# A change to a kernel

A Trainium2 kernel in raw Bass. Each change is traced through the code before it is run; then its result is given, and at the end why.

## The inputs

From the reference program:

~~~python
D_MODEL = 1024
BATCH = 1
SEQ = 1024
DEPTH = 1
DEC_BATCH = 8
DEC_SEQ = 16
PAST_LEN = 1024
CHUNK = 64
ML_HEADS = 4
ML_DH = D_MODEL // ML_HEADS
ML_W = ML_HEADS * ML_DH
CONV_CH = D_MODEL
CONV_W = 31
CONV_BUF = CONV_W - 1
XA_HEADS = 4
XA_DH = D_MODEL // XA_HEADS
XA_W = XA_HEADS * XA_DH
MEM_LEN = 256
N_BRANCH = 3
BRANCH_W = 1024
D_FF = -(-8 * D_MODEL // (3 * 256)) * 256
IN_SIZES = (ML_W, ML_W, ML_W, ML_W, ML_HEADS, ML_HEADS, 2 * CONV_CH, XA_W, N_BRANCH * D_MODEL)
N_IN = sum(IN_SIZES)
IN_SPLITS = tuple(int(s) for s in np.cumsum(IN_SIZES)[:-1])
RMS_EPS = 1e-6
LN_EPS = 1e-5
kernel_name = "hybrid_mlstm_conformer_memxattn_stream_step"
_drawn_inputs = setup_inputs
def setup_inputs(seed: int = 0) -> dict:
    key = jax.random.key(seed)
    ks = jax.random.split(key, 32)
    nrm = lambda k, shape, s: jax.random.normal(k, shape, jnp.float32) * s
    gain = lambda k, shape: 1.0 + 0.05 * jax.random.normal(k, shape, jnp.float32)
    f_bias = jnp.linspace(3.0, 6.0, ML_HEADS, dtype=jnp.float32)[None, :] + nrm(ks[0], (DEPTH, ML_HEADS), 0.1)
    i_bias = nrm(ks[1], (DEPTH, ML_HEADS), 0.1)
    return {
        "x_prompt": nrm(ks[2], (BATCH, SEQ, D_MODEL), 1.0),
        "x_sample": nrm(ks[3], (DEC_BATCH, DEC_SEQ, D_MODEL), 1.0),
        "mem_prompt": nrm(ks[4], (BATCH, MEM_LEN, D_MODEL), 1.0),
        "state_mlstm_c": nrm(ks[5], (DEPTH, DEC_BATCH, ML_HEADS, ML_DH, ML_DH), ML_DH ** -0.5),
        "state_mlstm_n": nrm(ks[6], (DEPTH, DEC_BATCH, ML_HEADS, ML_DH), 0.1),
        "state_mlstm_m": nrm(ks[7], (DEPTH, DEC_BATCH, ML_HEADS), 0.5),
        "state_conv": nrm(ks[8], (DEPTH, DEC_BATCH, CONV_BUF, CONV_CH), 0.5),
        "cache_mem_k": nrm(ks[9], (DEPTH, DEC_BATCH, MEM_LEN, XA_HEADS, XA_DH), 1.0),
        "cache_mem_v": nrm(ks[10], (DEPTH, DEC_BATCH, MEM_LEN, XA_HEADS, XA_DH), 1.0),
        "norm_mix_pre": gain(ks[11], (DEPTH, D_MODEL)),
        "norm_mix_post": gain(ks[12], (DEPTH, D_MODEL)),
        "norm_ffn_pre": gain(ks[13], (DEPTH, D_MODEL)),
        "norm_ffn_post": gain(ks[14], (DEPTH, D_MODEL)),
        "w_in": nrm(ks[15], (DEPTH, D_MODEL, N_IN), D_MODEL ** -0.5),
        "b_gate": jnp.concatenate([i_bias, f_bias], axis=-1),
        "mlstm_head_norm": gain(ks[16], (DEPTH, ML_W)),
        "conv_w": nrm(ks[17], (DEPTH, CONV_W, CONV_CH), CONV_W ** -0.5),
        "conv_b": nrm(ks[18], (DEPTH, CONV_CH), 0.02),
        "conv_ln_g": gain(ks[19], (DEPTH, CONV_CH)),
        "conv_ln_b": nrm(ks[20], (DEPTH, CONV_CH), 0.02),
        "mem_norm": gain(ks[21], (DEPTH, D_MODEL)),
        "w_mem_kv": nrm(ks[22], (DEPTH, D_MODEL, 2 * XA_W), D_MODEL ** -0.5),
        "w_branch": nrm(ks[23], (DEPTH, N_BRANCH, BRANCH_W, D_MODEL), BRANCH_W ** -0.5),
        "w_out": nrm(ks[24], (DEPTH, D_MODEL, D_MODEL), D_MODEL ** -0.5),
        "w_ffn_in": nrm(ks[25], (DEPTH, D_MODEL, 2 * D_FF), D_MODEL ** -0.5),
        "w_ffn_out": nrm(ks[26], (DEPTH, D_FF, D_MODEL), D_FF ** -0.5),
    }
def setup_inputs(seed=0):
    import zlib
    import numpy as np
    out = dict(_drawn_inputs(seed))
    spreads = {}
    factors = {'conv_ln_b': 4.655}
    for name, (base, spread) in spreads.items():
        noise = np.random.default_rng([zlib.crc32(name.encode()), seed]).standard_normal(out[name].shape)
        drawn = base * np.exp(spread * noise) if base else spread * noise
        out[name] = __import__('jax').numpy.asarray(drawn.astype(out[name].dtype))
    for name, factor in factors.items():
        out[name] = (out[name] * factor).astype(out[name].dtype)
    return out
~~~

## The kernel

This version passes the check below. Parts that the changes do not touch are left out, as marked.

~~~python
from contextlib import ExitStack
import concourse.bass as bass
from concourse import mybir
F32 = mybir.dt.float32
F32R = mybir.dt.float32r
ACT = mybir.ActivationFunctionType
ALU = mybir.AluOpType
AX_X = mybir.AxisListType.X
P = 128
D = 1024
KT = D // P
SEQ = 1024
NB, TS = 8, 16
NTOK = SEQ + NB * TS
NT = NTOK // P
NPT = SEQ // P
TC = NTOK // 3
H, DH = 4, 256
# ... lines 19 to 38 left out
class Steps:
    def __init__(self, eng, sem):
        self.eng, self.sem, self.base, self.n = eng, sem, 0, 0
    def mark(self, ins):
        ins.then_inc(self.sem, 1)
        self.n += 1
    def wait(self, back=0):
        self.eng.wait_ge(self.sem, self.base + self.n - back)
# ... lines 47 to 56 left out
def hybrid_step(nc, a, o):
    ctx = ExitStack()
    with ctx:
        def sb(name, shape, dt=F32, scope=ctx):
            return scope.enter_context(nc.sbuf_tensor(name, shape, dt))
        def sem(name):
            return ctx.enter_context(nc.semaphore(name))
# ... lines 64 to 66 left out
        ident = sb("ident", [P, P])
# ... lines 68 to 87 left out
        x_in = sb("x_in", [P, 2, D], F32, s_norm)
        sq = sb("sq", [P, D], F32, s_norm)
        x_s = sb("x_s", [P, 2, D], F32, s_norm)
# ... lines 91 to 96 left out
        hist_in = stage[0:4 * CB, :, 0:D]
# ... lines 98 to 126 left out
        q_in, k_in = sb("q_in", [P, 2, KT, P], F32, s_ml), sb("k_in", [P, 2, KT, P], F32, s_ml)
        v_in, o_in = sb("v_in", [P, KT, P], F32, s_ml), sb("o_in", [P, KT, P], F32, s_ml)
        v1 = sb("v1", [P, H, E1], F32, s_ml)
        oy = sb("oy", [P, 2, H, DH], F32, s_ml)
        kw = sb("kw", [P, H, DH], F32, s_ml)
        decay = sb("decay", [P, H, P], F32, s_ml)
        sT = sb("sT", [P, H, P], F32, s_ml)
        num = sb("num", [P, H, E1], F32, s_ml)
        C_T = sb("C_T", [P, H, 2, E1], F32, s_ml)
        y_T = sb("y_T", [P, 2, 4, P], F32, s_ml)
        den, rden, ssq, hr0, hr, hs = (sb(n, [P, H], F32, s_ml) for n in ("den", "rden", "ssq", "hr0", "hr", "hs"))
        qm = sb("qm", [P, 2, NB * (P + TS)], F32, s_ml)
        Cb_T = sb("Cb_T", [P, 2, 2, E1], F32, s_ml)
        v_own = sb("v_own", [P, 2, DH], F32, s_ml)
        n_in = y_T[0:NB * H, 0, 0:2].rearrange("p k c -> p (k c)")
        n_T = sb("n_T", [P, 2, NB * H], F32, s_ml)
        n_cols = sb("n_cols", [P, KT], F32, s_ml)
        n_row = o_in[0:KT, 0]
        keep8 = sb("keep8", [NB, H], F32, s_ml)
        s_ml.close()
        s_ff = ExitStack()
        m_hi, m_lo = sb("m_hi", [P, KT, TC], F32R, s_ff), sb("m_lo", [P, KT, TC], F32R, s_ff)
        mix_in = sb("mix_in", [P, KT, TC], F32, s_ff)
        x2 = sb("x2", [P, 3, D], F32, s_ff)
        nat = sb("nat", [P, 3, D], F32, s_ff)
        post = sb("post", [P, 2, D], F32, s_ff)
        ff_tmp = sb("ff_tmp", [P, 4, TC], F32, s_ff)
        n_ss, n_v, n_r = (sb(n, [P, 9], F32, s_ff) for n in ("n_ss", "n_v", "n_r"))
        oT, th = ff_tmp[:, 0:2], ff_tmp[:, 2:4]
        n_junk = ff_tmp[:].rearrange("p a n -> p (a n)")[:, 0:D]
        nT = u_tail[:].rearrange("p k n -> p (k n)")[:, 0:D].rearrange("p (n k c) -> p n k c", n=2, k=4)
        s_ff.close()
        s_xa = ExitStack()
        xq_in = sb("xq_in", [P, 2, KT, P], F32, s_xa)
        mk_T, mv = sb("mk_T", [P, KT, MEM], F32, s_xa), sb("mv", [P, 2, D], F32, s_xa)
# ... lines 162 to 169 stand in the diff
        gate_in = sb("gate_in", [P, 2, NTOK], F32, s_br)
        part_out = sb("part_out", [P, 2, NTOK], F32, s_br)
        s_ln = ExitStack()
        cT = sb("cT", [P, KT, NTOK], F32, s_ln)
        ln_x = sb("ln_x", [P, KT, TC], F32, s_ln)
        ln_r = sb("ln_r", [P, TC], F32, s_ln)
        s_ln.close()
        prev_in = sb("prev_in", [P, 2, NTOK], F32, s_br)
        s_br.close()
        proj_d = nc.dram_tensor("proj_d", (NPROJ, P, NTOK), F32, kind="Internal").ap()
        conv_d = nc.dram_tensor("conv_d", (KT, P, NTOK), F32, kind="Internal").ap()
        kvT_d = nc.dram_tensor("kvT_d", (2 * KT, P, MEM), F32, kind="Internal").ap()
        part_d = nc.dram_tensor("part_d", (KT, P, NTOK), F32, kind="Internal").ap()
        early_sems = ExitStack()
        early = []
        def early_sem(name):
            early.append(early_sems.enter_context(nc.semaphore(name)))
            return early[-1]
        def clear_early(eng):
            eng.sem_clear(range(min(x.num for x in early), max(x.num for x in early) + 1))
        w_loaded = [sem(f"w_loaded{s}") for s in range(RAW)]
        w_hi_done, w_lo_done, w_used = sem("w_hi_done"), sem("w_lo_done"), sem("w_used")
        phase_done = sem("phase_done")
        act_steps, dve_steps, pool_steps = sem("act_steps"), sem("dve_steps"), sem("pool_steps")
        st = {}
        w_in_v = a["w_in"][0].rearrange("(k p) c -> p k c", p=P)
        w_kv_v = a["w_mem_kv"][0].rearrange("(k p) c -> p k c", p=P)
        w_br_v = a["w_branch"][0].rearrange("b (k p) c -> b p k c", p=P)
        w_out_v = a["w_out"][0].rearrange("(k p) c -> p k c", p=P)
        w_fi_v = a["w_ffn_in"][0].rearrange("(k p) c -> p k c", p=P)
        w_fo_v = a["w_ffn_out"][0].rearrange("(z k p) c -> z p k c", p=P, k=FK)
        def load_w(sp, u, s, src, kt=KT):
            if not isinstance(u, int) or u >= RAW:
                sp.wait_ge(w_lo_done, u - RAW + 1)
# ... lines 204 to 226 left out
        wif_lo_done = sem("wif_lo_done")
        vec_loaded, tap_loaded, hist_loaded, wif_loaded = (early_sem(n) for n in ("vec_loaded", "tap_loaded", "hist_loaded", "wif_loaded"))
        consts_ready, vec_T, vec_copied, hist_Tr = (early_sem(n) for n in ("consts_ready", "vec_T", "vec_copied", "hist_Tr"))
        wif_zero, wif_hi_done = sem("wif_zero"), sem("wif_hi_done")
# ... lines 231 to 260 left out
        def pool_norm(pool):
# ... lines 262 to 266 left out
            for t, v in ((ident[:], 0.0), (sel[:], 0.0), (later[:], 0.0), (own[:], 1.0), (minus_half[:], -0.5), (ln_eps[:], LN_EPS)):
                steps.mark(nc.gpsimd.memset(t, v))
            steps.wait()
            steps.mark(nc.gpsimd.affine_select(out=ident[:], in_=ident[:], compare_op=ALU.not_equal, fill=1.0, base=0,
# ... lines 271 to 345 left out
        def pe_norm(pe):
            pe.wait_ge(consts_ready, 1)
            pe.wait_ge(vec_loaded, 7 * 16)
            nc.tensor.transpose(PS[:, 5, 0:7 * KT], vec_in[:], ident[0:7 * KT, 0:7 * KT])
            pe.wait_ge(tap_loaded, 16)
            for g in range(2):
                last = nc.tensor.transpose(PS[:, 5, 64 + 124 * g:188 + 124 * g], tap_in[:, g], ident[0:124, 0:124])
            last.then_inc(vec_T, 1)
            pe.wait_ge(hist_loaded, 16)
            for n, bank in enumerate((6, 7, 4, 5)):
                if bank == 5:
                    pe.wait_ge(vec_copied, 1)
                for q in range(4):
                    k = 4 * (n % 2) + q
                    last = nc.tensor.transpose(PS[:, bank, 120 * q:120 * (q + 1)], hist_in[:, n // 2, k * P:(k + 1) * P], ident[0:120, 0:120])
                last.then_inc(hist_Tr, 1)
            def turn(t, b):
                pe.wait_ge(x_scaled, t + 1)
                for h in range(2):
                    if not isinstance(t, int) or t > 1:
                        pe.wait_ge(x_gained, 2 * (t - 2) + h + 1)
                    for q in range(4):
                        last = nc.tensor.transpose(PS[:, 2 * b + h, P * q:P * (q + 1)], x_s[:, b, P * (4 * h + q):P * (4 * h + q + 1)], ident[:])
# ... lines 369 to 376 left out
        def dve_norm(dve):
            steps = st["dve"] = Steps(dve, dve_steps)
            steps.mark(nc.vector.memset(mean_mat[:], 1.0 / D))
# ... lines 380 to 390 left out
            def scale(t, b):
                dve.wait_ge(x_sq, t + 1)
                nc.vector.tensor_scalar(x_r0[:, b:b + 1], x_ss[:, b:b + 1], 1.0 / D, RMS_EPS, ALU.mult, ALU.add).then_inc(x_var, 1)
# ... lines 394 to 461 left out
        def pe_memkv(pe):
            def turn(j, b):
# ... lines 464 to 466 left out
                for z in range(2):
                    last = nc.tensor.transpose(PS[:, 2 + b, P * z:P * (z + 1)], kv_T[:, b, P * z:P * (z + 1)], ident[:])
# ... lines 469 to 484 left out
        state_m_loaded, wif_used, gate_read = sem("state_m_loaded"), sem("wif_used"), sem("gate_read")
        g_dve, g_act, gate_turned, gates_done, m_stored = sem("g_dve"), sem("g_act"), sem("gate_turned"), sem("gates_done"), sem("m_stored")
        p_copied = sem("p_copied")
        stage_stored = [sem("stage_stored0"), sem("stage_stored1")]
        glu_loaded, c_stored = [sem("glu_loaded0"), sem("glu_loaded1")], [sem("c_stored0"), sem("c_stored1")]
        conv_done = sem("conv_done")
        cT_loaded, tail_turned, tail_read, tail_stored, hist_moved = sem("cT_loaded"), sem("tail_turned"), sem("tail_read"), sem("tail_stored"), sem("hist_moved")
        ln_mean, ln_centred, ln_sq, ln_var, ln_std, ln_scaled, ln_z, ln_tanh, ln_y, ln_hi, ln_lo = (
            sem(n) for n in ("ln_mean", "ln_centred", "ln_sq", "ln_var", "ln_std", "ln_scaled", "ln_z", "ln_tanh", "ln_y", "ln_hi", "ln_lo"))
        tail_p, tail_s = part_out[0:CB, 0, 0:D], part_out[:, 1, 0:D]
# ... lines 495 to 630 left out
        def pe_proj(pe):
# ... lines 632 to 648 left out
            for n in range(2):
                for q in range(4):
                    t = 4 * n + q
                    last = nc.tensor.transpose(PS[:, 6 + n, P * q:P * (q + 1)], g_rows[:, P * t:P * (t + 1)], ident[:])
                last.then_inc(gate_turned, 1)
            pe.wait_ge(gate_read, 2)
            nc.tensor.transpose(PS[:, 6, 0:P], g_rows[:, P * NPT:NTOK], ident[:])
# ... lines 656 to 661 left out
            for g in range(2):
                for h in range(2):
                    if g:
                        pe.wait_ge(tail_read, h + 1)
                    for q in range(4):
                        k = 4 * h + q
                        out = PS[0:CB, 6 + h, P * q:P * (q + 1)] if g == 0 else PS[:, 6 + h, P * q:P * (q + 1)]
                        last = nc.tensor.transpose(out, u_tail[:, k, 0:CB] if g == 0 else u_tail[:, k, CB:CB + P], ident[:])
# ... lines 670 to 800 left out
        gate_loaded, part_stored = [sem("gate_loaded0"), sem("gate_loaded1")], [sem("part_stored0"), sem("part_stored1")]
        part_done, part_mul = sem("part_done"), sem("part_mul")
        prev_loaded = [sem("prev_loaded0"), sem("prev_loaded1")]
# ... lines 804 to 831 left out
                    split_hi(act, U_BR + KT * n + RAW * i + s + SPLIT, U_BR // RAW + 2 * n + i + (s + SPLIT) // RAW, (s + SPLIT) % RAW)
        def pool_branch(pool, n):
            with pool.Fori(0, 2) as i:
                for s in range(RAW):
                    split_lo(pool, U_BR + KT * n + RAW * i + s + SPLIT, (s + SPLIT) % RAW)
        def pe_branch(pe, n, ready, count):
            pe.wait_ge(ready, count)
            def body(i):
                for s in range(RAW):
                    J = KT * n + RAW * i + s
                    if not isinstance(J, int) or J > 1:
                        pe.wait_ge(part_done, J - 1)
                    use_unit(pe, U_BR + J, s, banks(s % 2), a_hi, a_lo)
            br_laps(pe, n, body)
        def dve_branch(dve, n):
            def body(i):
                for s in range(RAW):
                    J = KT * n + RAW * i + s
                    lap = 2 * n + i
                    dve.wait_ge(w_used, U_BR + J + 1)
                    dve.wait_ge(gate_loaded[s % 2], 16 * (2 * lap + s // 2 + 1))
                    if not isinstance(J, int) or J > 1:
                        dve.wait_ge(part_stored[s % 2], 16 * (2 * lap + s // 2))
                    nc.vector.scalar_tensor_tensor(out=thirds(part_out[:, s % 2]), in0=thirds(gate_in[:, s % 2]), scalar=1.0,
                                                   in1=PS[:, 3 * (s % 2):3 * (s % 2) + 3, 0:TC], op0=ALU.add,
                                                   op1=ALU.mult).then_inc(part_mul if n else part_done, 1)
                    if n:
                        dve.wait_ge(part_mul, J - KT + 1)
                        dve.wait_ge(prev_loaded[s % 2], 16 * (2 * (lap - 2) + s // 2 + 1))
                        nc.vector.tensor_tensor(part_out[:, s % 2], part_out[:, s % 2], prev_in[:, s % 2], ALU.add).then_inc(part_done, 1)
            br_laps(dve, n, body)
        qk_loaded, vo_loaded = [sem("qk_loaded0"), sem("qk_loaded1")], sem("vo_loaded")
        (ml_M, ml_S, ml_turn, ml_D, ml_exp, ml_v1, ml_kw, ml_o, ml_sT, ml_intra, ml_U, ml_inter, ml_num, ml_rden, ml_sq,
         ml_var, ml_pow, ml_y, ml_upd, ml_state, ml_yT, ml_gain, ml_hi, ml_lo, ml_init) = (
# ... lines 866 to 878 stand in the diff
        def ml_tiles(eng, chunk, steps=None, per=0):
            chunk(0, 0, 0)
            with eng.Fori(0, (NPT - 2) // 2) as i:
                if steps:
                    steps.enter(i, 2 * per)
                chunk(2 * i + 1, 1, i)
                chunk(2 * i + 2, 0, i + 1)
            if steps:
                steps.leave((NPT - 2) // 2)
            chunk(NPT - 1, 1, (NPT - 1) // 2)
        def sp_mlstm(sp):
            def tiles(first, t):
                return proj_d[first:first + KT, :, tok(t)].rearrange("k p n -> p k n")
            def load(t, b):
                if not isinstance(t, int) or t > 0:
                    sp.wait_ge(ml_turn, 3 * t)
                sp.dma_start(v_in[:], tiles(VV, t)).then_inc(vo_loaded, 16)
                sp.dma_start(o_in[:], tiles(OO, t)).then_inc(vo_loaded, 16)
                if not isinstance(t, int) or t > 1:
                    sp.wait_ge(ml_inter, H * (t - 1))
                sp.dma_start(q_in[:, b], tiles(QQ, t)).then_inc(qk_loaded[b], 16)
                sp.dma_start(k_in[:, b], tiles(KK, t)).then_inc(qk_loaded[b], 16)
            sp.dma_start(n_in, a["state_mlstm_n"][0].rearrange("b h d -> (b h) d")).then_inc(n_loaded, 16)
            load(0, 0)
            load(1, 1)
            with sp.Fori(0, (NPT - 2) // 2) as i:
                load(2 * i + 2, 0)
                load(2 * i + 3, 1)
            load(SB, 0)
            sp.wait_ge(ml_turn, 3 * (SB + 1))
            sp.dma_start(nb_in, a["state_mlstm_n"][0]).then_inc(n_loaded, 16)
            sp.wait_ge(ml_inter, H * NPT)
# ... lines 911 to 926 stand in the diff
            sp.wait_ge(nu_new, 1)
            sp.dma_start(o["s_n"][0], nb_in).then_inc(fin_stored, 16)
            sp.wait_ge(nf_copied, 3)
            sp.dma_start(o["p_n"][0, 0].rearrange("h (z p) -> (h z) p", z=2), n_row).then_inc(fin_stored, 16)
            for h in range(H):
                sp.wait_ge(fc_copied, h + 1)
                sp.dma_start(c_dram(o["p_c"], 0, h), fc_out(h)).then_inc(fin_stored, 16)
            sp.wait_ge(fin_stored, 16 * (2 + H))
            for b in range(2):
                sp.wait_ge(cb_stored[b], 16 * NB * H // 2 + 16)
        def fc_out(h):
            return (q_in if h < 2 else k_in)[:, 0].rearrange("p (n z a) c -> p n z (a c)", n=2, z=2)[:, h % 2]
        def pe_mlstm(pe):
            def scores(t, b, uses):
                first = isinstance(t, int) and t == 0
                def state_read(banks):
                    if not first:
                        pe.wait_ge(ml_state, KT * (t - 1) + banks)
                state_read(2)
                for h in range(H):
                    last = nc.tensor.matmul(PS[:, 1, P * h:P * (h + 1)], sel[:, h], M_rows[:, tok(t)], start=True, stop=True)
                last.then_inc(ml_M, 1)
                pe.wait_ge(qk_loaded[b], 32 * (uses + 1))
                for h in range(H):
                    for z in range(2):
                        last = nc.tensor.matmul(PS[:, 0, P * h:P * (h + 1)], k_in[:, b, 2 * h + z], q_in[:, b, 2 * h + z],
                                                start=z == 0, stop=z == 1)
                last.then_inc(ml_S, 1)
                pe.wait_ge(vo_loaded, 32 * (t + 1))
                for n, src in enumerate((v_in, o_in, k_in[:, b])):
                    state_read(4 + 2 * n)
                    for k in range(KT):
                        last = nc.tensor.transpose(PS[:, 2 + 2 * n + k // 4, P * (k % 4):P * (k % 4 + 1)], src[:, k], ident[:])
                    last.then_inc(ml_turn, 1)
                pe.wait_ge(ml_v1, t + 1)
                if not first:
                    y_turn(t - 1, 1 - b)
                pe.wait_ge(ml_sT, t + 1)
                for h in range(H):
                    if h == 2 and not first:
                        pe.wait_ge(ml_gain, 2 * t)
                    nc.tensor.matmul(PS[:, h, 0:E1], sT[:, h], v1[:, h], start=True, stop=True).then_inc(ml_intra, 1)
            def y_turn(t, b):
                pe.wait_ge(ml_y, t + 1)
                for n in range(2):
                    for q in range(4):
                        k = 4 * n + q
                        last = nc.tensor.transpose(PS[:, 2 + n, P * q:P * (q + 1)], oy[:, b, k // 2, P * (k % 2):P * (k % 2 + 1)], ident[:])
                    last.then_inc(ml_yT, 1)
            def chunk(t, b, uses):
                scores(t, b, uses)
                pe.wait_ge(ml_o, t + 1)
                pe.wait_ge(ml_kw, t + 1)
                if isinstance(t, int) and t == 0:
                    pe.wait_ge(ml_init, 1)
                for h in range(H):
                    for z in range(2):
                        last = nc.tensor.matmul(PS[:, 4 + h, 0:E1], q_in[:, b, 2 * h + z], C_T[:, h, z], start=z == 0, stop=z == 1)
                    last.then_inc(ml_inter, 1)
                for h in range(H):
                    if h < 2:
                        pe.wait_ge(ml_U, H * t + 2 * (h + 1))
                    else:
                        pe.wait_ge(ml_num, H * t + 2 * (h - 1))
                    for z in range(2):
                        nc.tensor.matmul(PS[:, 2 * h + z, 0:E1], kw[:, h, P * z:P * (z + 1)], v1[:, h], start=True, stop=True).then_inc(ml_upd, 1)
            pe.wait_ge(n_loaded, 16)
            for z in range(2):
                last = nc.tensor.transpose(PS[:, 2, 32 * z:32 * (z + 1)], n_in[:, P * z:P * (z + 1)], ident[0:32, 0:32])
            nc.tensor.transpose(PS[0:NB, 2, 64:64 + H], keep_r[:, NPT:NSEG], ident[0:H, 0:H]).then_inc(nf_turn, 1)
            pe.wait_ge(nf_copied, 1)
            ml_tiles(pe, chunk)
            scores(SB, 0, SB // 2)
            pe.wait_ge(ml_o, SB + 1)
            pe.wait_ge(ml_kw, SB + 1)
            pe.wait_ge(ml_U, H * (SB + 1))
            with pe.Fori(0, H) as h:
# ... lines 1004 to 1015 stand in the diff
                    r = NB * h + b
                    if b < NB - 1:
                        state_turn(b + 1)
                    pe.wait_ge(sc_own, r + 1)
                    if b > 1:
                        pe.wait_ge(sc_new, r - 1)
                    for z in range(2):
                        last = nc.tensor.matmul(PS[:, 2 + b % 2, DH * z:DH * (z + 1)], v_own[:, b % 2, P * z:P * (z + 1)],
                                                kw[:, bass.ds(h, 1)].rearrange("p h d -> p (h d)"), start=True, stop=True)
                    last.then_inc(sc_upd, 1)
                    pe.wait_ge(sc_CT, r + 3)
                    for z in range(2):
                        last = nc.tensor.matmul(PS[:, 4, 0:E1], qm[:, z, P * b:P * (b + 1)], Cb_T[:, b % 2, z],
                                                start=b == 0 and z == 0, stop=b == NB - 1 and z == 1)
                last.then_inc(ml_inter, 1)
            for h in range(H):
                last = nc.tensor.matmul(PS[0:NB, 6 + h // 2, DH * (h % 2):DH * (h % 2 + 1)], own[:], kw[:, h], start=True, stop=True)
            last.then_inc(nu_done, 1)
            pe.wait_ge(nf_copied, 2)
            nc.tensor.transpose(PS[0:KT, 5, 0:P], n_cols[:], ident[:]).then_inc(nf_turn, 1)
            def final_state(h):
                if h > 1:
                    pe.wait_ge(fc_copied, h - 1)
                for ze in range(2):
                    for zd in range(2):
                        last = nc.tensor.transpose(PS[:, h % 2, DH * ze + P * zd:DH * ze + P * (zd + 1)],
                                                   C_T[:, h, zd, P * ze:P * (ze + 1)], ident[:])
                last.then_inc(fc_turn, 1)
            final_state(0)
            final_state(1)
            y_turn(SB, 0)
            final_state(2)
            final_state(3)
# ... lines 1049 to 1105 left out
        def keep_col(h, s):
            if isinstance(s, int) and isinstance(h, int):
                return keep_b[:, h, s:s + 1]
            if isinstance(h, int):
                return keep_b[:, h, bass.ds(s, 1)]
            return keep_b[:, bass.ds(h, 1), s:s + 1].rearrange("p h s -> p (h s)")
# ... lines 1112 to 1124 left out
        def dve_mlstm(dve):
# ... lines 1126 to 1166 left out
            def chunk(t, b, uses):
# ... lines 1168 to 1171 left out
                for h in range(H):
                    for z in range(2):
                        dve.wait_ge(ml_upd, KT * t + 2 * h + z + 1)
                        nc.vector.scalar_tensor_tensor(out=C_T[:, h, z], in0=C_T[:, h, z], scalar=keep_col(h, t), in1=PS[:, 2 * h + z, 0:E1],
                                                       op0=ALU.mult, op1=ALU.add).then_inc(ml_state, 1)
                rows(t, b)
            steps.mark(nc.vector.memset(C_T[:], 0.0))
            steps.mark(nc.vector.memset(v1[:, :, DH:E1], 1.0))
            steps.link(nc.vector.memset(qm[:], 0.0))
            dve.sem_inc(ml_init, 1)
            dve.wait_ge(nf_turn, 1)
            steps.mark(nc.vector.tensor_copy(n_T[:].rearrange("p z n -> p (z n)"), PS[:, 2, 0:2 * NB * H]))
            nc.vector.tensor_copy(keep8[:], PS[0:NB, 2, 64:64 + H]).then_inc(nf_copied, 1)
            ml_tiles(dve, chunk, steps, 3)
            dve.wait_ge(ml_state, KT * NPT)
            nc.vector.tensor_copy(n_cols[:].rearrange("p (h z) -> p h z", h=H), C_T[:, :, :, DH]).then_inc(nf_copied, 1)
            front(SB, 0, 1)
            dve.sem_inc(sc_CT, 2)
            for b in range(2):
                dve.sem_inc(cb_stored[b], 16)
            with dve.Fori(0, H) as h:
                for z in range(2):
                    last = nc.vector.tensor_copy(qm[:, z].rearrange("p (b r) -> p b r", b=NB)[:, :, 0:TS],
                                                 q_in[:, 0, bass.ds(2 * h + z, 1)].rearrange("p k (b r) -> p (k b) r", b=NB))
                last.then_inc(sc_qm, 1)
                for b in range(NB):
                    r = NB * h + b
                    if b > 1:
                        dve.wait_ge(sc_upd, r - 1)
                    nc.vector.tensor_scalar(v_own[:, b % 2], v1[:, bass.ds(h, 1), 0:DH].rearrange("p h d -> p (h d)"), own[:, b:b + 1], None,
                                            ALU.mult).then_inc(sc_own, 1)
                    if b:
                        new_state(dve, h, b - 1)
                new_state(dve, h, NB - 1)
                inter(SB, h, 4, H * SB + h + 1)
            dve.wait_ge(nu_done, 1)
            dve.wait_ge(n_loaded, 32)
            for h in range(H):
                last = nc.vector.scalar_tensor_tensor(out=nb_in[:, h], in0=nb_in[:, h], scalar=keep8[:, h:h + 1],
# ... lines 1211 to 1216 stand in the diff
            gain(SB)
        def new_state(dve, h, b):
# ... lines 1219 to 1230 stand in the diff
            sp.dma_start(mk_T[:], kvT_d[0:KT].rearrange("k p m -> p k m")).then_inc(mkv_loaded, 16)
            sp.dma_start(mv[:], o["p_mem_v"][0, 0].rearrange("(z m) h d -> m z (h d)", m=P)).then_inc(mkv_loaded, 16)
            def load(t, b):
                if not isinstance(t, int) or t > 1:
                    sp.wait_ge(xa_S, t - 1)
                sp.dma_start(xq_in[:, b], proj_d[XQ:XQ + KT, :, tok(t)].rearrange("k p n -> p k n")).then_inc(xq_loaded[b], 16)
            def cache(name, b, slot):
                v = a[name][0].rearrange("b (z m) h d -> b m z (h d)", m=P)
                v = v[b] if isinstance(b, int) else v[bass.ds(b, 1)].rearrange("b m z c -> (b m) z c")
                sp.dma_start(cache_in[:, slot], v).then_inc(cache_loaded[slot], 16)
            load(0, 0)
            load(1, 1)
            with sp.Fori(1, NPT // 2) as i:
# ... lines 1244 to 1262 stand in the diff
                if not isinstance(t, int) or t > 1:
                    pe.wait_ge(xa_exp, t - 1)
                for h in range(H):
                    for z in range(2):
                        last = nc.tensor.matmul(PS[:, 2 * b + h // 2, MEM * (h % 2):MEM * (h % 2 + 1)], xq_in[:, b, 2 * h + z],
                                                mk_T[:, 2 * h + z], start=z == 0, stop=z == 1)
                last.then_inc(xa_S, 1)
            def p_turn(t, b):
                pe.wait_ge(xa_p, t + 1)
                if not isinstance(t, int) or t > 0:
                    pe.wait_ge(xa_copied, t)
                for m in range(2):
                    for h in range(H):
                        last = nc.tensor.transpose(PS[:, 4 + m, P * h:P * (h + 1)], prob[:, b, h, P * m:P * (m + 1)], ident[:])
                last.then_inc(xa_pT, 1)
            def out(t, b):
                pe.wait_ge(xa_copied, t + 1)
                if not isinstance(t, int) or t > 0:
                    pe.wait_ge(xa_half, 2 * t)
                for k in range(KT):
                    for m in range(2):
                        last = nc.tensor.matmul(PS[:, 6 + k // 4, P * (k % 4):P * (k % 4 + 1)], mv[:, m, P * k:P * (k + 1)],
                                                prob_T[:, b, m, k // 2], start=m == 0, stop=m == 1)
                last.then_inc(xa_y, 1)
            pe.wait_ge(mkv_loaded, 32)
            scores(0, 0, 0)
            scores(1, 1, 0)
            p_turn(0, 0)
            scores(2, 0, 1)
            p_turn(1, 1)
            out(0, 0)
            scores(3, 1, 1)
            p_turn(2, 0)
            out(1, 1)
            with pe.Fori(2, NPT // 2) as i:
                for b in range(2):
                    t = 2 * i + b
                    scores(t, b, i)
                    p_turn(t - 1, 1 - b)
                    out(t - 2, b)
            p_turn(NPT - 1, 1)
            out(NPT - 2, 0)
            out(NPT - 1, 1)
            pe.wait_ge(xa_half, 2 * NPT)
            pe.wait_ge(xa_exp, NPT)
            def k_turn(b, s, lap):
                pe.wait_ge(cache_loaded[s], 16 * (lap + 1))
                for g in range(2):
                    if not isinstance(b, int) or b > 0:
                        pe.wait_ge((ck_a, ck_d)[g], b)
                    for q in range(4):
                        k = 4 * g + q
                        for m in range(2):
                            last = nc.tensor.transpose(PS[:, 4 + k // 2, MEM * (k % 2) + P * m:MEM * (k % 2) + P * (m + 1)],
                                                       cache_in[:, s, m, P * k:P * (k + 1)], ident[:])
                    last.then_inc(ck_turn, 1)
            def k_scores(b, s, first=False, end=False):
                pe.wait_ge(ck_a, b + 1)
                pe.wait_ge(ck_d, b + 1)
                pe.wait_ge(ck_q, b + 1)
                for k in range(KT):
                    h = k // 2
                    last = nc.tensor.matmul(PS[:, h // 2, MEM * (h % 2):MEM * (h % 2 + 1)], xqm[:, s, k], ck_T[s][:, k],
# ... lines 1326 to 1345 stand in the diff
                                                    prob_T[:, 0, m, k // 2, bass.ds(TS * b, TS)], start=m == 0, stop=m == 1)
                    last.then_inc(cv_used, 1)
        def act_xattn(act):
            def probs(t, b, ready):
                act.wait_ge(xa_max, t + 1)
                if not isinstance(t, int) or t > 1:
                    act.wait_ge(xa_pT, t - 1)
                for h in range(H):
                    last = nc.scalar.activation(prob[:, b, h], PS[:, 2 * b + h // 2, MEM * (h % 2):MEM * (h % 2 + 1)], ACT.Exp,
                                                bias=smax[:, b, h:h + 1], accum_out=ssum[:, b, h:h + 1])
                last.then_inc(xa_exp, 1)
            def turned(t, b):
                act.wait_ge(xa_pT, t + 1)
                if not isinstance(t, int) or t > 1:
                    act.wait_ge(xa_y, t - 1)
                nc.scalar.copy(prob_T[:, b].rearrange("p m h j -> p m (h j)"), PS[:, 4:6]).then_inc(xa_copied, 1)
            def hi(t):
                for n in range(2):
                    act.wait_ge(xa_half, 2 * t + n + 1)
                    act.wait_ge(gates_done, 1)
                    nc.scalar.copy(A_hi[:, 4 * n:4 * n + 4, tok(t)], xa_T[:, n]).then_inc(xa_hi, 1)
            probs(0, 0, 0)
            probs(1, 1, 0)
            turned(0, 0)
            for t in (2, 3):
                probs(t, t % 2, 0)
                turned(t - 1, 1 - t % 2)
                hi(t - 2)
            with act.Fori(2, NPT // 2) as i:
                for b in range(2):
                    t = 2 * i + b
                    probs(t, b, 0)
                    turned(t - 1, 1 - b)
                    hi(t - 2)
# ... lines 1380 to 1382 left out
            def keys(b, s):
                act.wait_ge(ck_turn, 2 * b + 1)
# ... lines 1385 to 1406 left out
        def dve_xattn(dve):
# ... lines 1408 to 1442 left out
            def own_queries(b, s):
                if not isinstance(b, int) or b > 1:
                    dve.wait_ge(ck_used, b - 1)
                steps.link(nc.vector.memset(xqm[:, s], 0.0))
                c = slice(TS * b, TS * (b + 1)) if isinstance(b, int) else bass.ds(TS * b, TS)
                nc.vector.tensor_copy(xqm[:, s, :, c], xq_in[:, 0, :, c]).then_inc(ck_q, 1)
            def keys(b, s):
                dve.wait_ge(ck_turn, 2 * b + 2)
# ... lines 1451 to 1463 left out
            half(SB, cv_used, NB)
        early_sems.close()
        x2_loaded, post_loaded, mix_loaded, y_stored = sem("x2_loaded"), sem("post_loaded"), [sem(f"mix_loaded{r}") for r in range(4)], sem("y_stored")
        mix_hi, mix_lo = sem("mix_hi"), sem("mix_lo")
        f_copied, f_turned, f_nat = sem("f_copied"), sem("f_turned"), sem("f_nat")
        n_sq, n_var, n_pow, n_post, n_x2, n_xs, n_turned, n_gain, n_hi, n_lo, n_y = (
            sem(n) for n in ("n_sq", "n_var", "n_pow", "n_post", "n_x2", "n_xs", "n_turned", "n_gain", "n_hi", "n_lo", "n_y"))
        f_th, f_v, f_g, f_hi, f_lo = sem("f_th"), sem("f_v"), sem("f_g"), sem("f_hi"), sem("f_lo")
# ... lines 1472 to 1530 left out
        def pe_ffn(pe):
            def turn(third, c, b):
# ... lines 1533 to 1535 left out
                for n in range(3):
                    last = nc.tensor.transpose(PS[:, 6 + b, P * n:P * (n + 1)], oT[:, b, P * n:P * (n + 1)], ident[:])
                last.then_inc(f_turned, 1)
            def third_of(third, last):
# ... lines 1540 to 1546 left out
                for n in range(3):
                    pe.wait_ge(n_xs, 3 * third + n + 1)
                    for h in range(2):
                        if n == 2:
                            pe.wait_ge(n_gain, HALVES * third + h + 1)
                        for q in range(4):
                            k = 4 * h + q
                            t = nc.tensor.transpose(PS[:, 2 * (n % 2) + h, P * q:P * (q + 1)], nat[:, n, P * k:P * (k + 1)], ident[:])
# ... lines 1555 to 1562 left out
                def out_lap(i, first):
                    for s in range(RAW):
# ... lines 1565 to 1569 left out
                        if z and not (first and s == 1):
# ... lines 1571 to 1576 left out
        def act_ffn(act):
# ... lines 1578 to 1596 left out
            def third_of(third, last):
# ... lines 1598 to 1612 left out
                def in_lap(i, first, end):
                    for s in range(RAW):
# ... lines 1615 to 1619 left out
                        if s % 2 == 0:
                            gate(third, p, s // 2)
                            if not (first and s == 0):
# ... lines 1623 to 1649 left out
        def pool_ffn(pool):
# ... lines 1651 to 1661 left out
            def third_of(third, last):
# ... lines 1663 to 1671 left out
                def in_lap(i, first, end):
                    for s in range(RAW):
                        split_lo(pool, unit(third, KT + SPLIT + s) + RAW * i, (s + SPLIT) % RAW, FK if end and s > 1 else KT)
                        if s % 2 == 0 and not (first and s == 0):
# ... lines 1676 to 1695 left out
        def dve_ffn(dve):
# ... lines 1697 to 1702 left out
            def variance(third, n):
                dve.wait_ge(n_sq, NORMS * third + n + 2)
                nc.vector.tensor_scalar(n_v[:, n:n + 1], n_ss[:, n:n + 1], 1.0 / D, RMS_EPS, ALU.mult, ALU.add).then_inc(n_var, 1)
# ... lines 1706 to 1849 left out
_INS = ["x_prompt", "x_sample", "mem_prompt", "state_mlstm_c", "state_mlstm_n", "state_mlstm_m", "state_conv",
        "cache_mem_k", "cache_mem_v", "norm_mix_pre", "norm_mix_post", "norm_ffn_pre", "norm_ffn_post", "w_in",
        "b_gate", "mlstm_head_norm", "conv_w", "conv_b", "conv_ln_g", "conv_ln_b", "mem_norm", "w_mem_kv",
        "w_branch", "w_out", "w_ffn_in", "w_ffn_out"]
_OUTS = [("y_prompt", (1, SEQ, D)), ("y_sample", (NB, TS, D)), ("p_c", (1, 1, H, DH, DH)), ("p_n", (1, 1, H, DH)),
         ("p_m", (1, 1, H)), ("p_conv", (1, 1, CB, D)), ("p_mem_k", (1, 1, MEM, H, DH)),
         ("p_mem_v", (1, 1, MEM, H, DH)), ("s_c", (1, NB, H, DH, DH)), ("s_n", (1, NB, H, DH)), ("s_m", (1, NB, H)),
         ("s_conv", (1, NB, CB, D))]
# ... lines 1858 to 1872 left out
~~~

## The check

Each version is built for the chip and then run in the instruction-level simulator with its race detector on. The run must end, and the outputs must be finite and agree with the reference within bounds. A version can fail by a data race, a semaphore race, a deadlock, NaN or inf, wrong values, a read of memory that it has not written, or a refusal by the build. The simulator fills memory that was never written with NaN and refuses most reads of bytes that still belong to an earlier tile.

## Change 1, to the kernel above

~~~diff
--- before.py
+++ after.py
@@ -162,8 +162,8 @@
         prob = sb("prob", [P, 2, H, MEM], F32, s_xa)
         prob_T = sb("prob_T", [P, 2, 2, H, P], F32, s_xa)
         xa_T = sb("xa_T", [P, 2, 4, P], F32, s_xa)
-        cache_in = sb("cache_in", [P, 2, 2, D], F32, s_xa)
-        xqm = sb("xqm", [P, 2, KT, P], F32, s_xa)
+        cache_in = sb("cache_in", [P, 4, 2, D], F32, s_xa)
+        xqm = prob_T[:].rearrange("p b m h j -> p b (m h) j")
         smax, ssum, rsum = (sb(n, [P, 2, H], F32, s_xa) for n in ("smax", "ssum", "rsum"))
         s_xa.close()
         s_br = ExitStack()
@@ -866,13 +866,14 @@
             sem(n) for n in ("ml_M", "ml_S", "ml_turn", "ml_D", "ml_exp", "ml_v1", "ml_kw", "ml_o", "ml_sT", "ml_intra", "ml_U",
                              "ml_inter", "ml_num", "ml_rden", "ml_sq", "ml_var", "ml_pow", "ml_y", "ml_upd", "ml_state",
                              "ml_yT", "ml_gain", "ml_hi", "ml_lo", "ml_init"))
-        n_loaded, cb_loaded, cb_stored = sem("n_loaded"), [sem("cb_loaded0"), sem("cb_loaded1")], [sem("cb_stored0"), sem("cb_stored1")]
+        n_loaded, cb_loaded, cb_stored = sem("n_loaded"), [sem(f"cb_loaded{s}") for s in range(4)], [sem("cb_stored0"), sem("cb_stored1")]
         sc_T, sc_CT, sc_own, sc_upd, sc_new, sc_qm, sc_n, fin_stored = (
             sem(n) for n in ("sc_T", "sc_CT", "sc_own", "sc_upd", "sc_new", "sc_qm", "sc_n", "fin_stored"))
         nf_turn, nf_copied, nu_done, nu_new, fc_turn, fc_copied = (
             sem(n) for n in ("nf_turn", "nf_copied", "nu_done", "nu_new", "fc_turn", "fc_copied"))
         SB = NPT
-        cb_in, cb_new = q_in[:, 1].rearrange("p (n z a) c -> p n z (a c)", n=2, z=2), k_in[:, 1].rearrange("p (n z a) c -> p n z (a c)", n=2, z=2)
+        cb_in = [x.rearrange("p (n z a) c -> p n z (a c)", n=2, z=2)[:, n] for x in (q_in[:, 1], o_in) for n in range(2)]
+        cb_new = k_in[:, 1].rearrange("p (n z a) c -> p n z (a c)", n=2, z=2)
         nb_in = v_in[0:NB].rearrange("p k c -> p (k c)").rearrange("p (h d) -> p h d", h=H)
         def tok(t):
             return slice(P * t, P * (t + 1)) if isinstance(t, int) else bass.ds(P * t, P)
@@ -911,16 +912,16 @@
             def c_dram(t, b, h):
                 v = t[0, b].rearrange("h (z e) d -> h e z d", z=2)
                 return v[h] if isinstance(h, int) else v[bass.ds(h, 1)].rearrange("h e z d -> (h e) z d")
-            for b in range(2):
-                sp.dma_start(cb_in[:, b], c_dram(a["state_mlstm_c"], b, 0)).then_inc(cb_loaded[b], 16)
+            for b in range(4):
+                sp.dma_start(cb_in[b], c_dram(a["state_mlstm_c"], b, 0)).then_inc(cb_loaded[b], 16)
             def head(h, last):
                 for b in range(NB):
                     sp.wait_ge(sc_new, NB * h + b + 1)
                     sp.dma_start(c_dram(o["s_c"], b, h), cb_new[:, b % 2]).then_inc(cb_stored[b % 2], 16)
-                    if b < NB - 2:
-                        sp.dma_start(cb_in[:, b % 2], c_dram(a["state_mlstm_c"], b + 2, h)).then_inc(cb_loaded[b % 2], 16)
+                    if b < NB - 4:
+                        sp.dma_start(cb_in[b % 4], c_dram(a["state_mlstm_c"], b + 4, h)).then_inc(cb_loaded[b % 4], 16)
                     elif not last:
-                        sp.dma_start(cb_in[:, b % 2], c_dram(a["state_mlstm_c"], b + 2 - NB, h + 1)).then_inc(cb_loaded[b % 2], 16)
+                        sp.dma_start(cb_in[b % 4], c_dram(a["state_mlstm_c"], b + 4 - NB, h + 1)).then_inc(cb_loaded[b % 4], 16)
             with sp.Fori(0, H - 1) as h:
                 head(h, False)
             head(H - 1, True)
@@ -1004,12 +1005,12 @@
                 pe.wait_ge(ml_num, H * SB + h)
                 pe.wait_ge(sc_qm, h + 1)
                 def state_turn(b):
-                    pe.wait_ge(cb_loaded[b % 2], 16 * (NB // 2 * h + b // 2 + 1))
+                    pe.wait_ge(cb_loaded[b % 4], 16 * (NB // 4 * h + b // 4 + 1))
                     pe.wait_ge(sc_CT, NB * h + b + 1)
                     for ze in range(2):
                         for zd in range(2):
                             last = nc.tensor.transpose(PS[:, b % 2, DH * zd + P * ze:DH * zd + P * (ze + 1)],
-                                                       cb_in[:, b % 2, ze, P * zd:P * (zd + 1)], ident[:])
+                                                       cb_in[b % 4][:, ze, P * zd:P * (zd + 1)], ident[:])
                     last.then_inc(sc_T, 1)
                 state_turn(0)
                 for b in range(NB):
@@ -1211,6 +1212,7 @@
                                                       in1=PS[0:NB, 6 + h // 2, DH * (h % 2):DH * (h % 2 + 1)], op0=ALU.mult, op1=ALU.add)
             last.then_inc(nu_new, 1)
             dve.wait_ge(nf_turn, 2)
+            dve.wait_ge(sc_new, NB * H)
             nc.vector.tensor_copy(n_row, PS[0:KT, 5, 0:P]).then_inc(nf_copied, 1)
             denominators(SB)
             rows(SB, 0)
@@ -1219,12 +1221,12 @@
             r = NB * h + b
             dve.wait_ge(sc_upd, r + 1)
             dve.wait_ge(cb_stored[b % 2], 16 * (NB // 2 * h + b // 2 + 1))
-            nc.vector.scalar_tensor_tensor(out=cb_new[:, b % 2], in0=cb_in[:, b % 2], scalar=keep_col(h, NPT + b),
+            nc.vector.scalar_tensor_tensor(out=cb_new[:, b % 2], in0=cb_in[b % 4], scalar=keep_col(h, NPT + b),
                                            in1=PS[:, 2 + b % 2].rearrange("p (z d) -> p z d", z=2), op0=ALU.mult, op1=ALU.add).then_inc(sc_new, 1)
         xq_loaded, mkv_loaded = [sem("xq_loaded0"), sem("xq_loaded1")], sem("mkv_loaded")
         (xa_S, xa_max, xa_exp, xa_p, xa_pT, xa_copied, xa_y, xa_half, xa_hi, xa_lo) = (
             sem(n) for n in ("xa_S", "xa_max", "xa_exp", "xa_p", "xa_pT", "xa_copied", "xa_y", "xa_half", "xa_hi", "xa_lo"))
-        cache_loaded = [sem("cache_loaded0"), sem("cache_loaded1")]
+        cache_loaded = [sem(f"cache_loaded{s}") for s in range(4)]
         ck_turn, ck_a, ck_d, ck_q, ck_used, cv_used = (sem(n) for n in ("ck_turn", "ck_a", "ck_d", "ck_q", "ck_used", "cv_used"))
         ck_T = (mk_T, mv[:].rearrange("p z c -> p (z c)").rearrange("p (k m) -> p k m", k=KT))
         def sp_xattn(sp):
@@ -1244,19 +1246,19 @@
                 load(2 * i, 0)
                 load(2 * i + 1, 1)
             load(SB, 0)
-            for b in range(2):
+            for b in range(4):
                 cache("cache_mem_k", b, b)
-            with sp.Fori(1, NB // 2) as i:
-                for b in range(2):
-                    sp.wait_ge(ck_turn, 2 * (2 * i + b - 1))
-                    cache("cache_mem_k", 2 * i + b, b)
-            for b in range(2):
-                sp.wait_ge(ck_turn, 2 * (NB - 1 + b))
+            with sp.Fori(1, NB // 4) as i:
+                for s in range(4):
+                    sp.wait_ge(ck_turn, 2 * (4 * i + s - 3))
+                    cache("cache_mem_k", 4 * i + s, s)
+            for b in range(4):
+                sp.wait_ge(ck_turn, 2 * (NB - 3 + b))
                 cache("cache_mem_v", b, b)
-            with sp.Fori(1, NB // 2) as i:
-                for b in range(2):
-                    sp.wait_ge(cv_used, 2 * i + b - 1)
-                    cache("cache_mem_v", 2 * i + b, b)
+            with sp.Fori(1, NB // 4) as i:
+                for s in range(4):
+                    sp.wait_ge(cv_used, 4 * i + s - 3)
+                    cache("cache_mem_v", 4 * i + s, s)
         def pe_xattn(pe):
             def scores(t, b, lap):
                 pe.wait_ge(xq_loaded[b], 16 * (lap + 1))
@@ -1326,20 +1328,21 @@
                                             start=first and k % 4 == 0, stop=end and k % 4 == 3, skip_group_check=True)
                 last.then_inc(ck_used, 1)
             k_turn(0, 0, 0)
-            k_turn(1, 1, 0)
-            k_scores(0, 0, first=True)
-            with pe.Fori(1, NB // 2) as i:
-                for s in range(2):
-                    b = 2 * i + s
+            for b in range(1, 4):
+                k_turn(b, b, 0)
+                k_scores(b - 1, 1 - b % 2, first=b == 1)
+            with pe.Fori(1, NB // 4) as i:
+                for s in range(4):
+                    b = 4 * i + s
                     k_turn(b, s, i)
-                    k_scores(b - 1, 1 - s)
+                    k_scores(b - 1, 1 - s % 2)
             k_scores(NB - 1, 1, end=True)
             p_turn(SB, 0)
             pe.wait_ge(xa_copied, SB + 1)
-            with pe.Fori(0, NB // 2) as i:
-                for s in range(2):
-                    b = 2 * i + s
-                    pe.wait_ge(cache_loaded[s], 16 * (NB // 2 + i + 1))
+            with pe.Fori(0, NB // 4) as i:
+                for s in range(4):
+                    b = 4 * i + s
+                    pe.wait_ge(cache_loaded[s], 16 * (NB // 4 + i + 1))
                     for k in range(KT):
                         for m in range(2):
                             last = nc.tensor.matmul(PS[:, 6 + k // 4, bass.ds(P * (k % 4) + TS * b, TS)], cache_in[:, s, m, P * k:P * (k + 1)],
~~~

### Trace

1. The hunks, in order.
- `cache_in` grows from 2 to 4 slots. `xqm` stops being a tensor and becomes a view of `prob_T`.
- `cb_loaded` grows from 2 to 4 semaphores. `cb_in` becomes a list of four [P, 2, 256] views: two halves of `q_in[:, 1]` and two halves of `o_in`. `cb_new` keeps its view of `k_in[:, 1]`.
- `sp_mlstm`: four prologue loads, then a load distance of 4 and slots `b % 4`.
- `pe_mlstm` `state_turn`: new slot and wait count.
- `dve_mlstm`: an added `dve.wait_ge(sc_new, NB * H)` before the write of `n_row`.
- `new_state`: reads `cb_in[b % 4]`. `cache_loaded` grows to 4 semaphores.
- `sp_xattn`: K and V cache loads over 4 slots.
- `pe_xattn`: the K-turn loop and the V loop go to 4 slots.

2. Space. Old `s_xa`: xq_in, mk_T, mv, prob, prob_T and xqm at 8192 B each, xa_T 4096, cache_in 16384, small 96, giving 69,728 B. New: five times 8192 = 40,960, + 4096 + 32,768 + 96 = 77,920 B. With E1 = 257 (columns 0:DH plus the ones column), `s_ml` sums as q/k/v/o 24,576, v1 4112, oy 8192, kw 4096, decay 2048, sT 2048, num 4112, C_T 8224, y_T 4096, small 96, qm 9216, Cb_T 4112, v_own 2048, n_T and the rest 304, giving 77,280 B. `s_ff` is 5 * 12,288 + 8192 + 6144 + 108 = 75,884 B. The new scope therefore exceeds `s_ml` by at most 640 B. The persistent tensors and the norm scope are left out, so the total cannot be formed. A small risk remains.

3. Semaphore count. Four more are held from here on, and the Trainium skill gives 256 per NeuronCore. About 126 of those allocated before `early_sems.close()` are printed, besides the early ones and those in left-out lines. The total cannot be formed, so this is a second small risk.

4. Shapes of `cb_in`. `q_in[:, 1]` and `o_in` are both [P, 8, 128]. With n=2, z=2, a=2 each becomes [P, 2, 2, 256], and `[:, n]` gives [P, 2, 256]. `c_dram` yields "e z d" = [128, 2, 256], which matches. `cb_in[b % 4][:, ze, P * zd:P * (zd + 1)]` is [P, 128]. Every index into the list is a Python int, since `b` comes from `range(NB)`.

5. Is `o_in` free when slots 2 and 3 are first loaded? Its last tile load is in `load(SB, 0)`, and PE transposes it as the n=1 source. SP executes `sp.wait_ge(ml_turn, 3 * (SB + 1))` = 27 before `nb_in`, hence before the new loads. The n=1 increment for SB is the 26th. PE's transposes had waited on `vo_loaded`, so the old DMA has landed too. `q_in[:, 1]` is covered by `sp.wait_ge(ml_inter, H * NPT)`. Closed.

6. `cb_loaded` counts. Slot 0 is loaded with (h0,b0) in the prologue, (h0,b4) after `sc_new` 1, and (h1,b0) after `sc_new` 5. PE waits 16*(2h + b//4 + 1): 16, 32, then 48 for h=1, b=0. In a middle head, h=2, b=6 uses slot 2 and waits 16*(4+1+1) = 96, its sixth load: (0,2),(0,6),(1,2),(1,6),(2,2),(2,6). In the last head, b<4 loads b+4 and b>=4 loads nothing, giving 8 loads per slot; the wait for h=3, b=7 is 128. Equal.

7. Can a reload overwrite a slot in use? The reload of slot b%4 follows `sc_new` >= 8h+b+1. DVE's `new_state` read that slot, and waited `sc_upd` >= r+1. PE issues `state_turn(b)` before that update. The tensor engine page of the Trainium skill states that matmuls complete in program order, so the transpose has finished. The previous load of the slot was awaited by PE, so no two loads are in flight on one semaphore. `state_turn(4)` needs a load that depends only on `sc_new` for b=0, which needs nothing later, so there is no cycle.

8. `n_row = o_in[0:KT, 0]` now lies in slot 2. DVE's write follows `nf_turn` >= 2, which PE increments after all state transposes. Its own read of slot 2 in `new_state(h=3, b=6)` is covered by `sc_new` >= 32; exactly 4*8 increments have been issued earlier on the same queue, so the wait is satisfiable. The last DMA into slot 2 was awaited by PE for b=6. The store of `n_row` waits `nf_copied` 3. Closed.

9. `xqm` over `prob_T`: "p b m h j -> p b (m h) j" gives [P, 2, 8, 128] in float32, with adjacent dimensions merged. `xqm[:, s, k]` remains [P, 128], and the memset and copy forms keep their shapes.

10. Could `own_queries(0)` memset `xqm[:, 0]` while PE's `out(NPT - 2, 0)` still reads `prob_T[:, 0]`, or `own_queries(1)` while `out(NPT - 1, 1)` reads slot 1? `own_queries` has no wait for b=0 or 1. The PE wait on `xa_half` does not hold DVE. What would order it is DVE's own earlier `half(NPT - 1)`: `half(SB, cv_used, NB)` shows that `half` is DVE work taking a semaphore and count, for tiles presumably `xa_y`. `xa_y` reaching 8 follows every `out` matmul, and those followed the ACT copies through `xa_copied`. The body and the calls are left out; `act_xattn` finishes its tile loop before defining `keys`. No printed line contradicts the order.

11. Later reuse: `own_queries(b)` for b>1 waits `ck_used` >= b-1, so k_scores(b-2) on the same slot is done. ACT's `turned(SB, 0)` writes `prob_T[:, 0]` after `xa_pT` >= 9. PE issues `p_turn(SB, 0)` after `k_scores(NB - 1, ...)`, so all reads of `xqm` have completed, and DVE's writes were ordered by `ck_q` into PE. PE reads `prob_T[:, 0]` after `xa_copied` >= SB+1. No own-query write follows.

12. K cache. Prologue loads go into slots 0..3. In the single lap i=1, slot s waits `ck_turn` >= 2*(s+1), which is `k_turn(s)` complete at two increments each, then loads batch 4+s. PE waits 16 in lap 0 and 32 in lap 1. V loads wait `ck_turn` >= 2*(5+b), which is `k_turn(4+b)` complete. V counts on PE are 16*(3+i) = 48 and 64, matching the third and fourth loads per slot. The V lap waits `cv_used` >= s+1, the use of V batch s. No slot has two DMAs in flight.

13. PE order and parity. `for b in range(1, 4)` gives turn 1, scores 0 slot 0; turn 2, scores 1 slot 1; turn 3, scores 2 slot 0. In the loop, b=4 gives scores 3 slot 1, ..., b=7 gives scores 6 slot 0; then `k_scores(NB - 1, 1, end=True)`. The turn/score sequence is unchanged and `first` occurs only at batch 0, so the bits of banks 0 and 1 are cleared as before. `ck_T[s]` still gets 0 or 1.

14. V matmuls write banks 6 and 7 at columns 128*(k%4)+16*b with b = 4i+s covering 0..7 once. `cv_used` reaches 8, as `half(SB, cv_used, NB)` expects. K copies out of banks 4..7 finished before `k_scores(7)` by `ck_a` and `ck_d` >= 8.

15. Weighing. No printed fault was found. The riskiest new access is the first memset of `xqm` over `prob_T`, closed only by DVE's earlier `half` of the last tile in left-out lines. For `o_in`, `sp.wait_ge(ml_turn, 3 * (SB + 1))` and the added `sc_new` wait close the alias. Space (at most 640 B above `s_ml`) and semaphore count are residual risks. The forecast is a pass.

Verdict before the run: it passes the check (chance of passing: 85 in 100).

### Result

The version passed the check.

## Why change 1 passed

A near version failed with a data race:

~~~text
RaceCondition: Single-core race (core 0)
WRITE(o_in) without proper synchronization with prior op READ(o_in) which is DVE instruction #960, but this WRITE is only synchronized with DVE instructions through #959.
Prior Instruction I-6764 : DVE TensorScalarPtr out=[dt.float32@k_in_set+1024:[[2048, 128], [1, 512]]] in=[dt.float32@o_in_set:[[1024, 128], [1, 512]], dt.float32@keep_b_set:R[DVE_tmp_6769][[64, 128], [1, 1]], dt.float32@PS_set+1024:[[4096, 128], [1, 512]]] op0=AluOpType.mult reverse0=False op1=AluOpType.add reverse1=False apply_transpose=False is_tensor_scalar_addr=False is_scalar_tensor_tensor=True is_tensor_tensor_scan=False negate_second_output=False  update:S[sc_new]++1
[cut]
~~~

From that version to this one:

~~~diff
--- before.py
+++ after.py
@@ -1213,4 +1213,5 @@
             last.then_inc(nu_new, 1)
             dve.wait_ge(nf_turn, 2)
+            dve.wait_ge(sc_new, NB * H)
             nc.vector.tensor_copy(n_row, PS[0:KT, 5, 0:P]).then_inc(nf_copied, 1)
             denominators(SB)
~~~

The change puts `o_in` into `cb_in`: index 2 is its first half. `n_row = o_in[0:KT, 0]` occupies the start of the same bytes. The deciding rule, taken from the message, is that a DVE compute write such as that of `n_row` must be synchronized with DVE's earlier compute reads of its bytes, even on the same engine.

The near version lacks only `dve.wait_ge(sc_new, NB * H)`. Its message names a DVE read of `o_in` at offset 0, an output at `k_in` + 1024 and `PS` + 1024. These are slot 2, `cb_new[:, 0]` and bank 2, so an even batch using slot 2. Likely it is h=3, b=6, and the unnamed writer is likely the `n_row` copy.

Without the added wait, `nf_turn` orders DVE only through PE. PE's last wait on `sc_new` before that increment is for r-1 = 30, at b=7. Batch 6 produces increment 31. The wait of `new_state` for b=7, `cb_stored[1]` >= 16*(12+3+1) = 256, covers only the store of b=5. The new wait needs 32, all of them.

Before the change `o_in` held no cached state, so no wait was needed. PE's earlier reads of `o_in` are closed by `sp.wait_ge(ml_turn, 3 * (SB + 1))`, which is 27.

On a chip. No chip run of this version is shown, and a pass in the simulator leaves that open.

The trace in hindsight. The forecast was right. Step 8 decided it: it found `n_row` inside slot 2, named the read by `new_state(h=3, b=6)` and the wait for 32. The recounts agree: 77,280 and 77,920 B, 126 semaphores, and the waits 48, 96 and 128 on `cb_loaded`. Step 10 rested on left-out DVE lines and presumed that `half` waits on `xa_y`. The pass settles, for the simulator, that the `xqm` alias is ordered there, and that the space and semaphore doubts of steps 2 and 3 did not bite.

To carry over. When a load ring is extended into a borrowed buffer, list every other view of that buffer and check that its next write waits for the ring's last reader, on the same engine too. A wait reached through another engine may stop an increment or two short.
